# A change to a kernel

A Trainium2 kernel in raw Bass. Each change is traced through the code before it is run; then its result is given, and at the end why.

## The inputs

From the reference program:

~~~python
D_MODEL = 1024
BATCH = 1
SEQ = 512
DEPTH = 2
DEC_BATCH = 8
DEC_SEQ = 8
PAST_LEN = 2048
PAGE_SIZE = 128
N_EVEN = (DEPTH + 1) // 2
N_ODD = DEPTH // 2
ALPHA = (2 * DEPTH) ** 0.25
BETA = (8 * DEPTH) ** -0.25
LN_EPS = 1e-5
RMS_EPS = 1e-6
F32 = jnp.float32
A_WIDTH = D_MODEL // 2
POOL_WINDOWS = (2, 4, 8, 16)
A_GROUPS = len(POOL_WINDOWS)
A_GROUP_DIM = A_WIDTH // A_GROUPS
POOL_BUF = max(POOL_WINDOWS) - 1
B_WIDTH = D_MODEL // 2
B_HEADS = 4
B_HEAD_DIM = B_WIDTH // B_HEADS
CHUNK = 128
EVEN_IN = A_WIDTH + 2 * B_WIDTH
C_WIDTH = D_MODEL // 2
C_HEAD_DIM = 64
C_HEADS = C_WIDTH // C_HEAD_DIM
C_DECAY_LORA = 64
C_ICLR_LORA = 64
C_GATE_LORA = 128
C_COLS = 3 * C_WIDTH + C_DECAY_LORA + C_ICLR_LORA + C_GATE_LORA
RWKV_GN_EPS = 64e-5
D_HEADS = 8
D_NOPE = 64
D_ROPE = 32
D_VDIM = 64
Q_LORA = 256
KV_LORA = 128
D_WIDTH = D_HEADS * D_VDIM
D_COLS = Q_LORA + KV_LORA + D_ROPE
ODD_IN = C_COLS + D_COLS
MLA_SCALE = (D_NOPE + D_ROPE) ** -0.5
ROPE_BASE = 10000.0
~~~

The reference program's inputs, by name, type and shape:

~~~text
x_prompt: float32 [1, 512, 1024]
x_sample: float32 [8, 8, 1024]
state_pool_buf: float32 [1, 8, 15, 512]
state_rwkv: float32 [1, 8, 8, 64, 64]
state_shift: float32 [1, 8, 1, 1792]
cache_ckv: float32 [1, 160, 128, 128]
cache_kpe: float32 [1, 160, 128, 32]
page_table: int32 [8, 16]
ln_g: float32 [2, 2, 1024]
ln_b: float32 [2, 2, 1024]
w_in_even: float32 [1, 1024, 1536]
pool_w: float32 [1, 4, 128, 128]
pool_scale: float32 [1, 512]
sgu_ln_g: float32 [1, 512]
sgu_ln_b: float32 [1, 512]
sgu_w: float32 [1, 4, 128, 128]
sgu_b: float32 [1, 4, 128]
w_out_even: float32 [1, 1024, 1024]
w_in_odd: float32 [1, 1024, 2208]
rwkv_mu: float32 [1, 1792]
rwkv_w0: float32 [1, 512]
rwkv_w2: float32 [1, 64, 512]
rwkv_a0: float32 [1, 512]
rwkv_a2: float32 [1, 64, 512]
rwkv_g2: float32 [1, 128, 512]
rwkv_kk: float32 [1, 512]
rwkv_ka: float32 [1, 512]
rwkv_rk: float32 [1, 512]
rwkv_gn_g: float32 [1, 512]
rwkv_gn_b: float32 [1, 512]
mla_gq: float32 [1, 256]
mla_gkv: float32 [1, 128]
mla_wuq: float32 [1, 256, 768]
mla_wuk: float32 [1, 8, 128, 64]
mla_wuv: float32 [1, 8, 128, 64]
w_out_odd: float32 [1, 1024, 1024]
w_router: float32 [1024, 16]
router_bias: float32 [16]
w_gate: float32 [2, 16, 1024, 256]
w_up: float32 [2, 16, 1024, 256]
w_down: float32 [2, 16, 256, 1024]
~~~

## The kernel

This version passes the check below. Parts that the changes do not touch are left out, as marked.

~~~python
from contextlib import ExitStack
import numpy as np
import concourse.bass as bass
from concourse import mybir
ALU = mybir.AluOpType
ACT = mybir.ActivationFunctionType
AX = mybir.AxisListType
F32 = mybir.dt.float32
P = 128
D_MODEL = 1024
KC = D_MODEL // P
SEQ = 512
DEC_B, DEC_T = 8, 8
NS = DEC_B * DEC_T
T = SEQ + NS
ROWS = [P] * (SEQ // P) + [NS]
NT = len(ROWS)
# ... lines 18 to 33 left out
HD = 64
# ... lines 35 to 38 left out
N_EXP, EPG, NG = 16, 4, 4
# ... lines 40 to 44 left out
BIG = 1e30
SLOT = 2048
NSLOT = 5
def constant_table():
# ... lines 49 to 66 left out
    put("future", np.where(t <= i, 0.0, BIG))
# ... lines 68 to 92 left out
    put("unseen", np.where(seen, 0.0, BIG).reshape(P, -1))
# ... lines 94 to 97 left out
    put("iota", np.tile(np.arange(N_EXP) - float(N_EXP), (P, 1)))
# ... lines 99 to 127 left out
    before = lambda *names: [(name, t - 1, 0) for name in names] if t > 0 else []
    after = lambda *names: halves(t + 1, *names)
# ... lines 130 to 137 left out
    before = lambda *names: [(name, t - 1, 0) for name in names]
# ... lines 139 to 174 left out
FRONT = [("o", 0), ("p", 0), ("o", 1), ("mT", 0), ("p", 1), ("rt", 0), ("o", 2), ("mT", 1), ("p", 2), ("rt", 1),
         ("o", 3), ("mT", 2), ("p", 3), ("rt", 2), ("o", 4), ("p", 4), ("mT", 3), ("pos", 0), ("rt", 3),
         ("mT", 4), ("rt", 4), ("pos", 1)]
EARLY = [("o", 0), ("p", 0), ("o", 1), ("p", 1)]
FRONTS = [FRONT, [("mT", 0), ("o", 2), ("rt", 0)] + FRONT[FRONT.index(("mT", 1)):]]
assert sorted(EARLY + FRONTS[1]) == sorted(FRONT)
BATCHES = [(0, 3), (3, NT)]
C_ORDER = [12, 13, 4, 5, 6, 7, 0, 1, 2, 3, 8, 9, 10, 11]
PREPARE_JOBS = {"c": 2, "decay": 1, "iclr": 2, "norm": 2, "dT": 1, "bonus": 2, "cum": 1}
PREPARE = ([("c", 0), ("rms", 0), ("c", 1), ("ranks", 0), ("rope", 0), ("c", 2), ("iclr", 0), ("iclr", 1), ("decay", 0),
            ("latents", 0), ("c", 3), ("iclr", 2), ("iclr", 3), ("decay", 1), ("decay", 2), ("dT", 0), ("dT", 1), ("dT", 2),
            ("c", 4), ("dT", 3), ("dT", 4), ("decay", 3), ("decay", 4), ("key", 0), ("c", 5), ("key", 1), ("c", 6),
            ("norm", 0), ("key", 2), ("c", 7), ("norm", 1), ("key", 3), ("c", 8), ("norm", 2), ("bon", 0), ("bon", 1),
# ... lines 188 to 191 left out
for layer in range(LAYERS):
# ... lines 193 to 218 left out
def job(name, i=0):
    first, n = JOBS[name]
    assert 0 <= i < n, (name, i)
    return first + i
# ... lines 223 to 238 left out
BLOCKS = []
FIRST_EXPERT_BLOCK = []
BLOCK_AT = {}
def block(key, last_job):
    BLOCK_AT[key] = len(BLOCKS)
    BLOCKS.append((key, last_job))
# ... lines 245 to 248 left out
for layer in range(LAYERS):
    if layer == 1:
        for i, n in enumerate((7, 8, 6, 2, 3, 0, 1, 4, 5)):
            block(("oin", n), job(f"c{C_ORDER.index(2 * n + 1)}", 1) if n < 7 else job(f"dtok{NT - 1}"))
            if i % 3 == 2:
                for _ in range(2):
                    block(("scratch", f"{i}{_}"), None)
# ... lines 256 to 266 left out
LOADED = [n for n, (key, _) in enumerate(BLOCKS) if key[0] != "scratch"]
# ... lines 268 to 279 left out
def pack(spec, width, parts):
    out = np.zeros((P, width), np.float32)
# ... lines 282 to 285 left out
def lay_out(i):
    f = lambda name: np.asarray(i[name])
    rep = lambda a: np.broadcast_to(a.reshape(1, -1), (P, a.size))
# ... lines 289 to 368 left out
def program(nc, A, outs):
    ctx = ExitStack()
    with ctx:
# ... lines 372 to 386 left out
        work = sb("work", WORK)
# ... lines 388 to 436 left out
        logits_ready = sem("logits_ready")
        scores_ready = sem("scores_ready")
# ... lines 439 to 485 left out
        def bank(n, *shape):
            b = banks[n % NBANK]
            if not shape:
                return b[:, :]
            m = int(np.prod(shape))
            names = "abcd"[:len(shape)]
            v = b[:, 0:m]
            if len(shape) > 1:
                v = v.rearrange(f"p ({' '.join(names)}) -> p {' '.join(names)}", **dict(zip(names, shape)))
            return v
# ... lines 496 to 500 left out
        def take(eng, n):
            eng.wait_ge(filled[n % NBANK], n // NBANK + 1)
        def give(ins, n):
            ins.then_inc(emptied[n % NBANK], 1)
        def landed(eng, first, count):
            for n in range(max(first, first + count - NBANK), first + count):
                eng.wait_ge(emptied[n % NBANK], n // NBANK + 1)
# ... lines 508 to 526 left out
        def weights(pe, key):
            n = BLOCK_AT[key]
# ... lines 529 to 533 left out
            def step(ins):
                count[0] += 1
                ins.then_inc(s, 1)
                eng.wait_ge(s, count[0])
# ... lines 538 to 573 left out
        for _ in range(8):
# ... lines 575 to 578 left out
        score, biased, t0, t1, sel, gates, logit, both = g_
# ... lines 580 to 582 left out
        gs, gt, gm = (view(work, o + NT * NG * i, NT, NG) for i in range(3))
        o += 3 * NT * NG
        s1 = view(work, o, NT)
# ... lines 586 to 669 left out
        BG, KG = ([heads(2) for _ in range(2)] for _ in range(2))
        m_ = {k: heads() for k in ("M2", "N4", "M4", "XB", "W", "U", "V", "Q")}
        m_["A"], m_["GV"], m_["N2"], m_["XA"] = AG[:, 0], AG[:, 1], NX[:, 0], NX[:, 1]
        of_tile = [{k: heads() for k in ("Nd", "No", "Md", "G2")} for _ in range(2)]
# ... lines 674 to 679 left out
        E, FT, diag = (by_chunk(heads()) for _ in range(3))
# ... lines 681 to 743 left out
        def _(sp):
# ... lines 745 to 757 left out
            while n < len(BLOCKS):
                key = BLOCKS[n][0]
# ... lines 760 to 766 left out
                if key == ("scratch", 0):
# ... lines 768 to 779 left out
                if key[0] in ("w_gu", "w_down") and n - NSLOT >= FIRST_EXPERT_BLOCK[key[1]]:
                    layer = key[1]
# ... lines 782 to 808 left out
        def _(pool):
            def ln_params(k):
                pool.dma_start(lnp[:, :], A["ln"][k].partition_broadcast(P)).then_inc(ln_loaded, 16)
            def pool_mixture(layer):
                pool.wait_ge(rows_cleared, 16)
                pool.wait_ge(early_rows, layer + 1)
                for tile in range(NT):
                    if tile == BATCHES[1][0]:
# ... lines 817 to 835 left out
            def recurrence():
                pool.wait_ge(scaled_ready, 2 * NT)
                for tile in range(NT):
                    r = ROWS[tile]
                    d = of_tile[tile % 2]
                    for half in range(2):
                        one = c("ident64", r).unsqueeze(1).broadcast_to([r, 4, HD])
                        landed(pool, rec("bA", tile, half), 1)
                        pool.tensor_tensor(d["XA"][0:r, half], one, d["Nd"][0:r, half], ALU.subtract).then_inc(x0_ready, 1)
                    take(pool, rec("kA", tile, 1))
                    for a in (beta, kappa):
                        if tile < SAMPLE:
                            at = a[:, :, tok(tile)].rearrange("p j (c t) -> p j c t", c=2)
                            by = dec[:, :, 2 * tile:2 * tile + 2].unsqueeze(3).broadcast_to([P, 4, 2, CH])
                        else:
                            at = a[:, :, tok(tile)].rearrange("p j (b t) -> p j b t", b=DEC_B)
                            by = decS.unsqueeze(3).broadcast_to([P, 4, DEC_B, DEC_T])
                        pool.tensor_tensor(at, at, by, ALU.mult).then_inc(decayed, 1)
                    if tile < SAMPLE:
                        if tile > 0:
                            landed(pool, rec("EQ", tile - 1, 0), 2)
                        one = c("ident64").unsqueeze(1).unsqueeze(1).broadcast_to([P, 4, 2, HD])
                        by = dec[:, :, 2 * tile:2 * tile + 2].unsqueeze(3).broadcast_to([P, 4, 2, HD])
                        pool.tensor_tensor(diag, one, by, ALU.mult).then_inc(diag_ready, 1)
                    else:
# ... lines 861 to 867 left out
                        by = decS.unsqueeze(3).broadcast_to([P, 4, DEC_B, HD])
# ... lines 869 to 893 left out
            pool.dma_start(xrows[0:N_EXP * P].rearrange("(e p) d -> p e d", p=P), zero.unsqueeze(1).broadcast_to([P, N_EXP, D_MODEL]))\
# ... lines 895 to 918 left out
            kpe_of = kpeT[64:96, 0:SEQ].unsqueeze(1).broadcast_to([D_ROPE, 4, SEQ])
# ... lines 920 to 950 left out
        def _(pe):
# ... lines 952 to 969 left out
            def mixture(layer):
                L = f"{layer}."
                def router_logits(tile):
                    n = job(f"{L}rt{tile}")
# ... lines 974 to 981 left out
                def rows_before(batch):
                    n = job(f"{L}pos{batch}")
                    pos = bank(n, 3, N_EXP)
                    pe.wait_ge(counted, 2 * layer + batch + 1)
                    claim(pe, n)
                    at = work[:, both_at + N_EXP * 3 * batch:both_at + N_EXP * 3 * batch + 3 * N_EXP]
# ... lines 988 to 990 left out
                for kind, at in FRONTS[layer]:
# ... lines 992 to 999 left out
                    elif kind == "rt":
# ... lines 1001 to 1434 left out
            def attention(name, at):
# ... lines 1436 to 1513 left out
                    for b in range(DEC_B):
                        i = pe.matmul(bank(n, 4, NS)[rows[b % 2], b // 2, :], qlatS[:, b].rearrange("p h t -> p (h t)"),
                                      ckvT[:, SEQ:T], start=True, stop=True)
                    done(i, n)
                    claim(pe, n + 1)
                    for b in range(DEC_B):
                        i = pe.matmul(bank(n + 1, 4, NS)[rows[b % 2], b // 2, :], qpeS[0:32, b].rearrange("p h t -> p (h t)"),
                                      kpeT[0:32, SEQ:T], start=True, stop=True, tile_position=(0, HD * (b % 2)))
                    done(i, n + 1)
                elif name == "Sb":
                    for b in (2 * at, 2 * at + 1):
                        pe.wait_ge(keys_loaded[b % NPGB], 16 * (b // NPGB + 1))
                    for half in range(2):
                        for g in (2 * half, 2 * half + 1):
                            claim(pe, n + g)
                            for s, b in enumerate((2 * at, 2 * at + 1)):
                                pe.matmul(bank(n + g)[rows[s], :], qlatS[:, b].rearrange("p h t -> p (h t)"),
                                          kt[b % NPGB][:, 4 * g:4 * g + 4, :], start=True, stop=False)
                        for g in (2 * half, 2 * half + 1):
                            of = slice(32 * g, 32 * g + 32)
                            for s, b in enumerate((2 * at, 2 * at + 1)):
                                i = pe.matmul(bank(n + g)[rows[s], :], qpeS[of, b].rearrange("p h t -> p (h t)"),
                                              kr[b % NPGB][of, :], start=False, stop=True, tile_position=(32 * g, HD * s))
                            done(i, n + g)
                elif name == "Tb":
                    before = job(f"Sb{at}")
                    landed(pe, before, 4)
                    for g in range(5):
                        claim(pe, n + g)
                        for k in range(4 if g < 4 else 0):
                            i = pe.transpose(bank(n + g, 4, P)[:, k, :], sS[:, g, P * k:P * k + P], ident)
                        if g == 4:
                            i = pe.transpose(bank(n + g)[0:NS, 0:P], sOwn, ident)
                        done(i, n + g)
                elif name == "Ob":
                    landed(pe, job(f"Tb{at}"), 5)
                    for b in (2 * at, 2 * at + 1):
                        pe.wait_ge(values_loaded[b % NPGB], 16 * (b // NPGB + 1))
                    claim(pe, n)
                    for k in range(NPG):
                        for s, b in enumerate((2 * at, 2 * at + 1)):
                            pe.matmul(bank(n)[rows[s], 0:P], pTs[:, k, rows[s]], kv[b % NPGB][:, k, :],
                                      start=(k == 0), stop=False)
                    for s in range(2):
                        i = pe.matmul(bank(n)[rows[s], 0:P], pTo[0:NS, rows[s]], ckv[0:NS, NT - 1, :], start=False, stop=True)
                    done(i, n)
                elif name == "oT":
                    landed(pe, job(f"Ob{at}"), 1)
                    claim(pe, n)
                    done(pe.transpose(bank(n)[:, 0:P], oS, ident), n)
                elif name == "1.o":
                    for u in range(N_UNIT if at == 0 else 0):
                        landed(pe, job(f"O{u}"), 1)
                    half_output(1, 0, at)
                elif name == "1.p":
                    half_output(1, 1, at)
                elif name == "ydS":
                    for k in range(DEC_B // 2):
                        landed(pe, job(f"oT{k}"), 1)
                    claim(pe, n)
                    for h in range(NH):
                        i = pe.matmul(bank(n)[rows[h % 2], NS * (h // 2):NS * (h // 2) + NS], wuv[:, HD * h:HD * h + HD],
                                      oTs[:, h].rearrange("p b t -> p (b t)"), start=True, stop=True)
                    done(i, n)
                else:
                    assert False, name
            if LAYERS > 1:
                odd()
                mixture(1)
        @block.scalar
        def _(act):
            step = stepper(act, act_step)
            def copy_xT(name, tile):
                for g in range(2):
                    n = job(name, g)
                    take(act, n)
                    give(act.copy(xT[:, 4 * g:4 * g + 4, tok(tile)], bank(n, 4, P)[:, :, 0:ROWS[tile]]), n)
            def norm(k, tile):
                r = ROWS[tile]
                act.wait_ge(ln_var, NT * k + tile + 1)
# ... lines 1594 to 1601 stand in the diff
                    if (layer, tile) != (1, 0):
                        norm(2 * layer, tile)
                    if tile == 3:
                        router_scores(layer, 0)
                    copy_xT(f"{L}mT{tile}", tile)
                router_scores(layer, 1)
                act.wait_ge(ln_done, (2 * layer + 1) * NT)
                for tile in range(NT):
                    r = ROWS[tile]
                    act.activation(acc[0:r, tile, :], x[0:r, tile, :], ACT.Copy, scale=ALPHA).then_inc(acc_and_gates, 1)
                flag = is_crowded(act, layer)
                with act.If(flag > 0):
                    act.wait_ge(scattered[layer], 32 * NT)
                    for e in range(N_EXP):
                        for m in range(2):
                            for s, (a, nn) in enumerate(SPLITS):
                                n = job(f"{L}e{e}", 4 * m + 2 * s)
                                take(act, n)
                                give(act.activation(hg[:, e % 2, m, a:a + nn], bank(n)[:, 0:nn], ACT.Silu), n)
                    if layer == LAYERS - 1:
                        for tile in range(NT):
                            norm(2 * layer + 1, tile)
                with act.Else():
                    def load_rows(e):
                        act.dma_start(xg[:, e % NXG, :], xrows[P * e:P * e + P, :]).then_inc(xg_loaded[layer][e % NXG], 16)
                    def store_rows(e):
                        landed(act, ejob(layer, e, "D0"), 2)
                        act.dma_start(yrows[P * e:P * e + P, :], yS[:, e % NYS, :]).then_inc(y_stored[layer][e % NYS], 16)
                    act.wait_ge(scattered[layer], 32 * NT)
                    for e in range(NXG):
                        load_rows(e)
                    if layer == LAYERS - 1:
                        act.wait_ge(acc_and_gates, NT * LAYERS)
                        for tile in range(1, NT):
                            r = ROWS[tile]
                            for k in range(2):
                                act.activation(gate_matrix[0:r, tile - 1, k, 0:r], ident[0:r, 0:r], ACT.Copy,
                                               scale=gate2[0:r, tile, k:k + 1]).then_inc(acc_and_gates, 1)
                    for e in range(-1, N_EXP + 1):
                        if e + 1 < N_EXP:
                            n = ejob(layer, e + 1, "T0")
                            take(act, n)
                            give(act.copy(xgT[:, (e + 1) % 2, 0:4, :], bank(n, 4, P)), n)
                        if e > 0:
                            n = ejob(layer, e - 1, "HT")
                            take(act, n)
                            give(act.copy(hTS[:, (e - 1) % 2, :, :], bank(n, 2, P)), n)
                        if 0 <= e < N_EXP:
                            n = ejob(layer, e, "GU")
                            take(act, n)
                            if e > 0:
                                landed(act, ejob(layer, e - 1, "GU"), 1)
                            act.activation(hgS, bank(n)[:, 0:D_EXP], ACT.Silu).then_inc(silu_done[layer], 1)
                            if e + NXG < N_EXP:
                                take(act, ejob(layer, e, "T1"))
                                load_rows(e + NXG)
                            if e > 1:
                                store_rows(e - 2)
                        if e > 0:
                            n = ejob(layer, e - 1, "D0")
                            if e == N_EXP:
                                store_rows(N_EXP - 2)
                            if e - 1 >= NYS:
                                act.wait_ge(y_stored[layer][(e - 1) % NYS], 16 * ((e - 1) // NYS))
                            take(act, n)
                            give(act.copy(yS[:, (e - 1) % NYS, 0:512], bank(n)), n)
                    store_rows(N_EXP - 1)
                    if layer == LAYERS - 1:
                        for tile in range(NT):
                            norm(2 * layer + 1, tile)
            def gate(m):
                for s, (a, nn) in enumerate(HALVES):
                    n = au_job(m, s)
                    take(act, n)
                    give(act.activation(uT[:, m - 4, a:a + nn], bank(n)[:, 0:nn], ACT.Gelu), n)
            def pool_group(g):
                for s, (a, nn) in enumerate(SPLITS):
                    n = job(f"pool{g}", s)
                    take(act, n)
                    give(act.activation(cat[:, g, a:a + nn], bank(n)[:, 0:nn], ACT.Copy, scale=pscale[:, g:g + 1]), n)
# ... lines 1682 to 1714 left out
            def prepare(name, at):
# ... lines 1716 to 1729 left out
                elif name == "decay":
                    r = ROWS[at]
                    landed(act, n, 1)
                    act.activation(ld[at][0:r, :], ld[at][0:r, :], ACT.Sigmoid).then_inc(ld_ready, 1)
                elif name == "iclr":
                    for s, (a, nn) in enumerate(SPLITS):
                        take(act, n + s)
                        give(act.activation(beta[:, at, a:a + nn], bank(n + s)[:, 0:nn], ACT.Sigmoid, bias=a0[:, at:at + 1]),
# ... lines 1738 to 1748 left out
                elif name == "cum":
# ... lines 1750 to 1752 left out
                    if i == 0:
                        act.activation(xs[:, 13, :], xs[:, 13, :], ACT.Sigmoid).then_inc(act_step, 1)
# ... lines 1755 to 1853 left out
                    for g in range(4):
                        give(act.activation(sS[:, g, :], bank(n + g), ACT.Exp, scale=-1.0, bias=peakS,
                                            accum_out=sum5[:, g:g + 1]), n + g)
                elif name == "Tb":
                    if at > 0:
                        take(act, job(f"Ob{at - 1}"))
                    for g in (0, 2, 4):
                        take(act, n + g)
                        if g < 4:
                            give(act.copy(pTs[:, 4 * g:4 * g + 4, :], bank(n + g, 4, P)), n + g)
                        else:
                            give(act.copy(pTo[0:NS], bank(n + g)[0:NS, 0:P]), n + g)
                elif name == "scale":
                    norm(2, at)
                elif name == "oT":
                    take(act, n)
                    for s in range(2):
                        i = act.copy(oTs[:, :, 2 * at + s, :], ofpair(n)[:, s])
                    give(i, n)
            if LAYERS > 1:
                odd()
                mixture(1)
        @block.vector
        def _(dve):
            step = stepper(dve, dve_step)
            def row_stats(k, tile):
                r = ROWS[tile]
                for half in range(2):
                    i = dve.bn_stats(bn6[0:r, tile, half, :], acc[0:r, tile, 512 * half:512 * half + 512])
                step(i)
                step(dve.bn_aggr(mv[0:r, tile, :], bn6[0:r, tile, :, :]))
                dve.tensor_scalar(rstd[0:r, tile:tile + 1], mv[0:r, tile, 1:2], LN_EPS, None, ALU.add).then_inc(ln_var, 1)
            def sum_stats(tile):
                r = ROWS[tile]
                for half in range(2):
                    n = sum_job(tile, half)
                    take(dve, n)
                    i = dve.bn_stats(bn6[0:r, tile, half, :], bank(n)[0:r, :])
                step(i)
                step(dve.bn_aggr(mv[0:r, tile, :], bn6[0:r, tile, :, :]))
                dve.tensor_scalar(rstd[0:r, tile:tile + 1], mv[0:r, tile, 1:2], LN_EPS, None, ALU.add).then_inc(ln_var, 1)
            def center(k, tile):
                r = ROWS[tile]
                dve.wait_ge(ln_loaded, 16 * (k + 1))
                step(dve.scalar_tensor_tensor(x[0:r, tile, :], acc[0:r, tile, :], mv[0:r, tile, 0:1], lnp[0:r, 0:D_MODEL],
                                              ALU.subtract, ALU.mult))
            def center_sum(tile):
                r = ROWS[tile]
                dve.wait_ge(ln_loaded, 16 * 2 * LAYERS)
                for half in range(2):
                    cols = slice(512 * half, 512 * half + 512)
                    i = dve.scalar_tensor_tensor(x[0:r, tile, cols], bank(sum_job(tile, half))[0:r, :], mv[0:r, tile, 0:1],
                                                 lnp[0:r, cols], ALU.subtract, ALU.mult)
                step(i)
            def affine(k, tile):
                r = ROWS[tile]
                one = slice(tile, tile + 1)
                dve.wait_ge(ln_std, NT * k + tile + 1)
                step(dve.reciprocal(rstd[0:r, one], rstd[0:r, one]))
                for half, ready in enumerate((ln_left, ln_done)):
                    cols = slice(512 * half, 512 * half + 512)
                    dve.scalar_tensor_tensor(x[0:r, tile, cols], x[0:r, tile, cols], rstd[0:r, one],
                                             lnp[0:r, D_MODEL + 512 * half:D_MODEL + 512 * half + 512],
                                             ALU.mult, ALU.add).then_inc(ready, 1)
            def add_output(layer, half, tile):
                r = ROWS[tile]
                n = job(f"{layer}.{'op'[half]}{tile}")
                take(dve, n)
                cols = slice(512 * half, 512 * half + 512)
                give(dve.scalar_tensor_tensor(acc[0:r, tile, cols], x[0:r, tile, cols], ALPHA, bank(n)[0:r, :],
                                              ALU.mult, ALU.add), n)
            def norm_output(layer, tile):
                k = 2 * layer
                if (layer, tile) == (1, 0):
                    return
                for half in range(2):
                    if layer == 0 or ("op"[half], tile) not in EARLY:
                        add_output(layer, half, tile)
                for half in range(2):
                    landed(dve, job(f"{layer}.{'op'[half]}{tile}"), 1)
# ... lines 1934 to 1953 stand in the diff
            def route(layer, batch):
                a, b = BATCHES[batch]
                nt = b - a
# ... lines 1957 to 1965 stand in the diff
                both_of = of(t1)[:, :, 0:2 * NG]
                dve.tensor_tensor(hi, pair[:, :, :, 0], pair[:, :, :, 1], ALU.max)
                step(dve.tensor_tensor(both_of, pair[:, :, :, 0], pair[:, :, :, 1], ALU.add))
                hi2 = hi.rearrange("p t (g q) -> p t g q", q=2)
                sum2 = both_of.rearrange("p t (g q) -> p t g q", q=2)
# ... lines 1971 to 1979 stand in the diff
                dve.tensor_tensor(of(both), of(sel), of(t1), ALU.add).then_inc(sel_ready, 1)
                dve.wait_ge(sel_ready, 2 * layer + batch + 1)
                if batch == 0:
                    dve.tensor_copy(earlier[:, 1, :], both[:, 0, :])
                    dve.tensor_tensor(earlier[:, 2, :], both[:, 0, :], both[:, 1, :], ALU.add).then_inc(counted, 1)
                else:
                    dve.tensor_tensor(earlier[:, 1, :], earlier[:, 0, :], both[:, 3, :], ALU.add)
                    dve.tensor_tensor(earlier[NS:P, 2, :], earlier[NS:P, 0, :], both[NS:P, 3, :], ALU.add)
                    step(dve.tensor_tensor(earlier[0:NS, 2, :], earlier[0:NS, 0, :], both[0:NS, 3, :], ALU.add))
                    dve.tensor_tensor(earlier[0:NS, 2, :], earlier[0:NS, 2, :], both[0:NS, 4, :], ALU.add).then_inc(counted, 1)
                step(dve.tensor_tensor(of(gates), of(both), of(score), ALU.mult))
                step(dve.tensor_reduce(s2[:, a:b], of(gates), AX.X, ALU.add))
                step(dve.reciprocal(s2[:, a:b], s2[:, a:b]))
                step(dve.tensor_tensor(of(gates), of(gates), s2[:, a:b].unsqueeze(2).broadcast_to([P, nt, N_EXP]), ALU.mult))
            def assign(layer, batch):
                a, b = BATCHES[batch]
                nt = b - a
                of = lambda v: v[:, a:b]
                n = job(f"{layer}.pos{batch}")
                take(dve, n)
                pos = bank(n, 3, N_EXP)
                base = c("rowbase")
                if batch == 0:
                    give(dve.tensor_tensor(of(t0), pos, base.unsqueeze(1).broadcast_to([P, nt, N_EXP]), ALU.add), n)
                else:
                    dve.tensor_tensor(t0[:, 3], pos[:, 0], base, ALU.add)
                    dve.tensor_tensor(t0[0:NS, 4], pos[0:NS, 1], base[0:NS], ALU.add)
                    give(dve.tensor_reduce(s1[:, 0:1], pos[:, 2], AX.X, ALU.max), n)
                landed(dve, n, 1)
                for k, one in enumerate((sel, t1)):
                    dve.tensor_tensor(of(biased), of(one), of(t0), ALU.mult)
                    step(dve.tensor_tensor(of(one), of(one), of(gates), ALU.mult))
                    dve.tensor_reduce(row[:, a:b, k], of(biased), AX.X, ALU.add)
                    step(dve.tensor_reduce(gate2[:, a:b, k], of(one), AX.X, ALU.add))
                i = dve.tensor_copy(rowi[:, 2 * a:2 * b], row[:, a:b].rearrange("p t k -> p (t k)"))
                if batch == 0:
                    i.then_inc(early_rows, 1)
                    step(dve.tensor_tensor(earlier[:, 0, :], earlier[:, 2, :], both[:, 2, :], ALU.add))
                else:
                    step(dve.tensor_scalar(s1[:, 0:1], s1[:, 0:1], float(P), None, ALU.is_gt))
                    dve.tensor_copy(crowded[0:1, 0:1], s1[0:1, 0:1]).then_inc(rows_ready, 1)
            def mixture(layer):
# ... lines 2022 to 2028 stand in the diff
                norm_output(layer, 2)
                copy_logits(layer, 1)
# ... lines 2031 to 2040 stand in the diff
                flag = is_crowded(dve, layer)
                steps_before = step.count[0]
                with dve.If(flag > 0):
                    for e in range(N_EXP):
                        for m in range(2):
                            for s, (a, nn) in enumerate(SPLITS):
                                n = job(f"{L}e{e}", 4 * m + 2 * s)
                                landed(dve, n, 1)
                                take(dve, n + 1)
                                give(dve.tensor_tensor(hT[:, e % 2, m, a:a + nn], hg[:, e % 2, m, a:a + nn],
                                                       bank(n + 1)[:, 0:nn], ALU.mult), n + 1)
                        for half in range(2):
                            for tile in range(NT):
                                r = ROWS[tile]
                                n = job(f"{L}e{e}", 8 + NT * half + tile)
                                take(dve, n)
                                cols = slice(512 * half, 512 * half + 512)
                                give(dve.scalar_tensor_tensor(acc[0:r, tile, cols], bank(n)[0:r, :], gates[0:r, tile, e:e + 1],
                                                              acc[0:r, tile, cols], ALU.mult, ALU.add), n)
                    landed_all(dve, f"{L}e{N_EXP - 1}")
                    dve.sem_inc(combined, 2 * NT)
                    for tile in range(NT):
                        row_stats(2 * layer + 1, tile)
                        center(2 * layer + 1, tile)
                        affine(2 * layer + 1, tile)
                steps_after = step.count[0]
                step.count[0] = steps_before
                with dve.Else():
                    for e in range(-1, N_EXP + 1):
                        if e + 1 < N_EXP:
                            n = ejob(layer, e + 1, "T1")
                            take(dve, n)
                            give(dve.tensor_copy(xgT[:, (e + 1) % 2, 4:8, :], bank(n, 4, P)), n)
                        if 0 <= e < N_EXP:
                            n = ejob(layer, e, "GU")
                            dve.wait_ge(silu_done[layer], e + 1)
                            give(dve.tensor_tensor(hS[:, e % 2, :], hgS, bank(n)[:, D_EXP:], ALU.mult), n)
                        if e > 0:
                            n = ejob(layer, e - 1, "D1")
                            if e - 1 >= NYS:
                                dve.wait_ge(y_stored[layer][(e - 1) % NYS], 16 * ((e - 1) // NYS))
                            take(dve, n)
                            give(dve.tensor_copy(yS[:, (e - 1) % NYS, 512:], bank(n)), n)
                    landed(dve, ejob(layer, N_EXP - 1, "D1") - NBANK + 1, NBANK)
                    if layer < LAYERS - 1:
                        skipped = (N_EXP * (8 + 2 * NT) - N_EXP * len(SPARSE)) // NBANK
                        for b in range(NBANK):
                            dve.sem_inc(filled[b], skipped)
                            dve.sem_inc(emptied[b], skipped)
                    for s in range(NSLOT):
                        first = FIRST_EXPERT_BLOCK[layer]
                        dve.sem_inc(slot_loaded[s], 16 * sum(1 for j in range(NSLOT, 3 * N_EXP) if (first + j) % NSLOT == s))
                    def add_row(tile, k):
                        r = ROWS[tile]
                        if k == 0:
                            dve.wait_ge(gathered[layer][tile], 32)
                        dve.scalar_tensor_tensor(acc[0:r, tile, :], yg[0:r, tile, k, :], gate2[0:r, tile, k:k + 1],
                                                 acc[0:r, tile, :], ALU.mult, ALU.add).then_inc(combined, 1)
                        dve.wait_ge(combined, 2 * NT * layer + 2 * tile + k + 1)
                    for tile in range(NT):
                        if layer < LAYERS - 1 or tile == 0:
                            add_row(tile, 0)
                            add_row(tile, 1)
                            row_stats(2 * layer + 1, tile)
                            center(2 * layer + 1, tile)
                        else:
                            sum_stats(tile)
                            center_sum(tile)
                        affine(2 * layer + 1, tile)
                assert step.count[0] == steps_after
            dve.memset(aP[:, :, 0:16], 0.0)
            dve.memset(stat[:, :], 0.0)
            dve.memset(vmv, 0.0)
            dve.memset(zero, 0.0)
            step(dve.memset(acc_t[:, :], 0.0))
            dve.memset(aS[:, :, :, 0:1], 0.0).then_inc(cleared, 1)
            dve.wait_ge(buf_loaded, 16)
            dve.wait_ge(cleared, 1)
            dve.tensor_copy(aS[:, :, :, 0:POOL_BUF], bufT).then_inc(buf_in_place, 1)
            dve.wait_ge(buf_in_place, 1)
# ... lines 2121 to 2130 left out
            def pool_windows(g):
                w = WINDOWS[g]
                landed(dve, au_job(g, 0), 2)
                for s, (src, tmp) in enumerate(((aP, sumP), (aS, sumS))):
                    cur = src[:, g]
                    own = cur
                    width = cur.shape[-1]
                    for lev in range(g + 1):
# ... lines 2139 to 2141 left out
                        if s == 0:
                            step(dve.tensor_tensor(new[:, lo:], cur[:, lo:], cur[:, lo - sh:width - sh], ALU.add))
                        else:
                            step(dve.tensor_tensor(new[:, :, lo:], cur[:, :, lo:], cur[:, :, lo - sh:width - sh], ALU.add))
# ... lines 2146 to 2183 left out
            step(dve.tensor_tensor(WT, WT, c("triu").unsqueeze(1).broadcast_to([P, HB, P]), ALU.mult))
            dve.tensor_tensor(WTs[0:NS], WTs[0:NS], c("triu", NS)[:, 0:NS].unsqueeze(1).broadcast_to([NS, HB, NS]),
# ... lines 2186 to 2223 left out
            def prepare(name, at, begin, tail):
# ... lines 2225 to 2284 left out
                elif name == "key":
# ... lines 2286 to 2326 left out
            def recurrence(name, tile, half):
                r, prompt = ROWS[tile], tile < SAMPLE
                d = of_tile[tile % 2]
                mask = lambda k: c(("m" if prompt else "s") + k, r).unsqueeze(1).broadcast_to([r, 4, HD])
# ... lines 2331 to 2412 left out
                elif name == "select":
                    landed(dve, rec("tokV", tile), 1)
                    landed(dve, rec("pt", tile), 1)
                    own = c("ofbatch").unsqueeze(2).broadcast_to([P, DEC_B, HD])
                    for h in range(NH):
                        dve.tensor_tensor(own_of[h], pv[:, h % 2, h // 2, :].unsqueeze(1).broadcast_to([P, DEC_B, HD]), own,
# ... lines 2419 to 2426 left out
            def attention(name, at):
# ... lines 2428 to 2451 left out
                elif name == "S":
                    for hh in range(2):
                        w = 2 * (at % 2) + hh
                        first = BIG
# ... lines 2456 to 2539 left out
~~~

## The check

Each version is built for the chip and then run in the instruction-level simulator with its race detector on. The run must end, and the outputs must be finite and agree with the reference within bounds. A version can fail by a data race, a semaphore race, a deadlock, NaN or inf, wrong values, a read of memory that it has not written, or a refusal by the build. The simulator fills memory that was never written with NaN and refuses most reads of bytes that still belong to an earlier tile.

## Change 1, to the kernel above

~~~diff
--- before.py
+++ after.py
@@ -1594,8 +1594,15 @@
                 act.activation(rstd[0:r, tile:tile + 1], rstd[0:r, tile:tile + 1], ACT.Sqrt).then_inc(ln_std, 1)
             def router_scores(layer, batch):
                 a, b = BATCHES[batch]
-                act.wait_ge(logits_ready, 2 * layer + batch + 1)
-                act.activation(score[:, a:b, :], logit[:, a:b, :], ACT.Sigmoid).then_inc(scores_ready, 1)
+                if batch == 0:
+                    act.wait_ge(logits_ready, layer + 1)
+                    act.activation(score[:, a:b, :], logit[:, a:b, :], ACT.Sigmoid).then_inc(scores_ready, 1)
+                else:
+                    for tile in range(a, b):
+                        r = ROWS[tile]
+                        n = job(f"{layer}.rt{tile}")
+                        take(act, n)
+                        give(act.activation(score[0:r, tile, :], bank(n)[0:r, 0:N_EXP], ACT.Sigmoid), n)
             def mixture(layer):
                 L = f"{layer}."
                 for tile in range(NT):
@@ -1934,20 +1941,20 @@
                 row_stats(k, tile)
                 center(k, tile)
                 affine(k, tile)
-            def first_of(out, key, top, a, b, width):
+            def first_of(out, key, top, a, b, width, op=ALU.is_equal):
                 nt = b - a
                 step(dve.tensor_reduce(top, key, AX.X, ALU.max))
                 step(dve.tensor_tensor(out, key, top.unsqueeze(2).broadcast_to([P, nt, width]), ALU.is_equal))
                 iota = c("iota")[:, 0:width].unsqueeze(1).broadcast_to([P, nt, width])
                 step(dve.tensor_tensor(out, out, iota, ALU.mult))
                 step(dve.tensor_reduce(top, out, AX.X, ALU.min))
-                step(dve.tensor_tensor(out, iota, top.unsqueeze(2).broadcast_to([P, nt, width]), ALU.is_equal))
+                step(dve.tensor_tensor(out, iota, top.unsqueeze(2).broadcast_to([P, nt, width]), op))
             def copy_logits(layer, tile):
                 r = ROWS[tile]
                 n = job(f"{layer}.rt{tile}")
                 take(dve, n)
                 give(dve.tensor_copy(logit[0:r, tile, :], bank(n)[0:r, 0:N_EXP]), n)
-                if tile + 1 in (b for _, b in BATCHES):
+                if tile + 1 == BATCHES[0][1]:
                     landed(dve, n, 1)
                     step(dve.memset(s2[:, 0:1], 0.0))
                     dve.memset(s2[:, 0:1], 0.0).then_inc(logits_ready, 1)
@@ -1957,9 +1964,12 @@
                 of = lambda v: v[:, a:b]
                 wide = lambda v: v.unsqueeze(3).broadcast_to([P, nt, NG, EPG])
                 v4 = lambda v: v[:, a:b].rearrange("p t (g e) -> p t g e", g=NG)
-                dve.wait_ge(scores_ready, 2 * layer + batch + 1)
                 if batch == 0:
+                    dve.wait_ge(scores_ready, layer + 1)
                     dve.wait_ge(router_loaded, 32)
+                else:
+                    for tile in range(a, b):
+                        landed(dve, job(f"{layer}.rt{tile}"), 1)
                 step(dve.tensor_tensor(of(biased), of(score), rbias.unsqueeze(1).broadcast_to([P, nt, N_EXP]), ALU.add))
                 pair = of(biased).rearrange("p t (q e) -> p t q e", e=2)
                 hi = of(t0)[:, :, 0:2 * NG]
@@ -1971,9 +1981,12 @@
                 dve.tensor_tensor(of(gs), hi2[:, :, :, 0], hi2[:, :, :, 1], ALU.add)
                 step(dve.tensor_tensor(of(gt), sum2[:, :, :, 0], sum2[:, :, :, 1], ALU.max))
                 step(dve.tensor_tensor(of(gs), of(gs), of(gt), ALU.max))
-                first_of(of(gm), of(gs), s1[:, a:b], a, b, NG)
-                step(dve.tensor_scalar(of(gt), of(gm), 2 * BIG, -BIG, ALU.mult, ALU.add))
-                step(dve.tensor_tensor(v4(t0), v4(biased), wide(of(gt)), ALU.min))
+                first_of(of(gm), of(gs), s1[:, a:b], a, b, NG, ALU.not_equal)
+                for t in range(a, b):
+                    one = lambda v: v[:, t].rearrange("p (g e) -> p g e", g=NG)
+                    i = dve.scalar_tensor_tensor(one(t0), gm[:, t].unsqueeze(2).broadcast_to([P, NG, EPG]), -BIG, one(biased),
+                                                 ALU.mult, ALU.add)
+                step(i)
                 first_of(of(sel), of(t0), s1[:, a:b], a, b, N_EXP)
                 step(dve.scalar_tensor_tensor(of(t0), of(sel), -2 * BIG, of(t0), ALU.mult, ALU.add))
                 first_of(of(t1), of(t0), s1[:, a:b], a, b, N_EXP)
@@ -2022,7 +2035,6 @@
                 L = f"{layer}."
                 dve.memset(nobody, 0.0)
                 dve.memset(earlier[:, 0, :], 0.0)
-                step(dve.memset(logit[:, NT - 1, :], 0.0))
                 norm_output(layer, 0)
                 norm_output(layer, 1)
                 copy_logits(layer, 0)
@@ -2031,10 +2043,9 @@
                 norm_output(layer, 3)
                 copy_logits(layer, 2)
                 route(layer, 0)
+                step(dve.memset(score[NS:P, NT - 1, :], 0.5))
                 norm_output(layer, 4)
-                copy_logits(layer, 3)
                 assign(layer, 0)
-                copy_logits(layer, 4)
                 route(layer, 1)
                 assign(layer, 1)
                 dve.wait_ge(acc_and_gates, NT * (layer + 1))
~~~

### Trace

1. The hunks in order:
   - ACT `router_scores`: batch 1 now reads banks rt3 and rt4 straight from PSUM, with `take`/`give`. Batch 0 keeps `logits_ready`/`scores_ready`, with count `layer + 1`.
   - `first_of` gains `op` for its last compare.
   - `copy_logits` signals only at tile 2.
   - `route` waits: `scores_ready` for batch 0, `landed` on rt3 and rt4 for batch 1.
   - `route` masking: `gm` becomes the inverse mask, and a per-tile `scalar_tensor_tensor` writes `t0`.
   - DVE `mixture`: the memset of `logit[:, 4]` goes, a memset of `score[64:128, 4]` comes, and `copy_logits` 3 and 4 go.

2. Semaphore counts. `logits_ready` gets one increment per layer, at `tile + 1 == BATCHES[0][1]`, which is 3, so tile 2. Layer 0 gives 1 and layer 1 gives 2. ACT waits for `layer + 1`: 1, then 2. `scores_ready` is incremented once per layer by the batch 0 activation and DVE waits for 1, then 2. Each wait has one producer and one value, so these agree.

3. Does every bank still have exactly one release? rt0, rt1 and rt2 are given by DVE `copy_logits`. rt3 and rt4 are given by ACT only, since `copy_logits(layer, 3)` and `(layer, 4)` are removed. The count per job stays one, and the PE's claims see the same totals on `emptied`.

4. Could the later release stall the PE? FRONT ends mT2, p3, rt2, o4, p4, mT3, pos0, rt3, mT4, rt4, pos1, with mT taking two jobs (`job(name, g)` for g in 0, 1). NBANK is on a left-out line; PSUM has eight banks. With pos0 = n, the jobs are rt3 = n+1, mT4 = n+2 and n+3, rt4 = n+4, pos1 = n+5. With eight banks, they reuse n-7 (mT2), n-6 (p3), n-5 (rt2), n-4 (o4) and n-3 (p4). All of these are released by ACT `copy_xT(mT2)` or by DVE `norm_output(3)`, `copy_logits(2)` and `norm_output(4)`. None needs rt3 released first. Layer 1's list has the same tail, because `FRONTS[1]` keeps everything from `("mT", 1)`.

5. Is there a cycle among the three engines? DVE: `route(0)`, memset, `norm_output(4)`, `assign(0)`, `route(1)`.
   - `norm_output(4)` needs ACT `norm` for tile 4. ACT reaches it after `router_scores(layer, 0)` and `copy_xT(mT3)`, neither of which waits on rt3.
   - `assign(0)` takes pos0, which the PE issues before rt3 and which needs `counted` from `route(0)`.
   - The PE's mT4 needs x of tile 4, from `norm_output(4)`. ACT copies mT4 and then takes rt3 and rt4. rt4 needs that mT4 copy, which is earlier in ACT's stream.
   - DVE `route(1)` waits on ACT's releases only.

   Every wait points backward, so no cycle appears.

6. Is batch 1's score visible to DVE? `give(act.activation(score[0:r, tile, :], ...), n)` raises `emptied` when the activation completes. The Trainium skill's PSUM page says that engine-attached updates fire on completion. `landed(dve, rt, 1)` waits for `n // NBANK + 1` on that bank, for both tiles. The previous job in the bank gives at most `n // NBANK`, and the next one cannot be filled before this release, so no other increment can satisfy the wait. The read of `score[:, 3:5]` is ordered.

7. Who writes all of `score[:, 3:5]`? Tile 3 has r = 128, so ACT covers it. Tile 4 has r = 64, so ACT writes partitions 0 to 63, and DVE's `score[NS:P, NT - 1, :]` writes 64 to 127 with 0.5, the sigmoid of the old zero. That memset is stepped before `route(1)`. The two writers touch disjoint partitions. Start partition 64 with 64 rows matches the existing `earlier[NS:P, 2, :]` operands. The removed `logit[:, 4]` memset leaves no reader: `logit` is now read only for tiles 0 to 2.

8. Can ACT's writes to `score[:, 3:5]` race an older use of `work`? They previously waited on DVE's second `logits_ready`. ACT now has already waited on the first one, at `tile == 3`, which follows DVE's `copy_logits(2)`. DVE's later `route(0)` works only on tiles 0 to 2 of `score`. In layer 1, layer 0's `of(gates)` product that reads `score` lies earlier in DVE's stream, and each such operation is stepped. The ordering stands. The older owners of those bytes are on left-out lines, but batch 0's `score` and `t0` writes happen before the new memset in the same region's program phase.

9. The PSUM operand: ACT reads `bank(n)[0:r, 0:N_EXP]`, fp32, and writes SBUF, which ScalarE may do. DVE no longer touches those banks, so no second engine reads them together.

10. The mask values. `iota` is -16 to -1 (first four: -16 to -13). `out * iota` is negative only at maxima, and the min gives the first one. With `not_equal`, `gm` is 0 for the chosen group and 1 for the others. Then `t0 = gm * -BIG + biased`: the chosen group gives `biased` exactly, the others give -1e30 after rounding. The old form gave min(biased, +1e30) or min(biased, -1e30), the same numbers. Only the `gm` call passes `op`; the `sel` and `t1` calls keep `is_equal`. The following `sel * -2 * BIG + t0` puts the first pick at -2e30, below -1e30, as before.

11. The new instruction's shapes: out, in0 and in1 are [128, 4, 4]; in0 is `gm[:, t]` broadcast over a zero step, and the scalar is an immediate. The lambda `one` uses `t` at once, so late binding does no harm. For batch 0 it runs t = 0, 1, 2 and for batch 1 t = 3, 4. Only the last carries `step(i)`. Do readers see the earlier ones? The Trainium skill calls VectorE a strict FIFO, and the step waits on the last instruction. The writes are on different tiles, and the same idiom is in `row_stats`. `hi`, aliased in `t0`, was last read before two steps, so the overwrite is safe. `gm`'s last write was stepped inside `first_of`.

12. Weighing: no fault is found. `ALU.not_equal` as a name of the enum cannot be confirmed from the printed lines, and is a small build risk. The riskiest new access is DVE's read of `score[:, 3:5]` written by ACT from PSUM; `landed(dve, job(f"{layer}.rt{tile}"), 1)` for both tiles closes it. The forecast is that the version passes.

Verdict before the run: it passes the check (chance of passing: 86 in 100).

### Result

The version passed the check. It also gave the right result on a Trainium2 chip.

## Why change 1 passed

A near version produced NaN or inf:

~~~text
NonfiniteError: work has 1024 nonfinite elements, 25%
~~~

From that version to this one:

~~~diff
--- before.py
+++ after.py
@@ -2036,6 +2036,4 @@
                 dve.memset(nobody, 0.0)
                 dve.memset(earlier[:, 0, :], 0.0)
-                dve.memset(biased[:, NT - 1, :], 0.0)
-                step(dve.memset(score[:, NT - 1, :], 0.0))
                 norm_output(layer, 0)
                 norm_output(layer, 1)
@@ -2046,4 +2044,5 @@
                 copy_logits(layer, 2)
                 route(layer, 0)
+                step(dve.memset(score[NS:P, NT - 1, :], 0.5))
                 norm_output(layer, 4)
                 assign(layer, 0)
~~~

The place most easily broken is the unused half of tile 4. Its rows are 0 to 63, so ACT's `score[0:r, tile, :]` leaves partitions 64 to 127, yet `route(layer, 1)` works on all 128. There it forms `both * score`, sums each row, takes `dve.reciprocal(s2[:, a:b], s2[:, a:b])`, and multiplies `gates` by it. A zero score row makes the sum 0, its reciprocal likely infinite, and 0 times that NaN.

The line that prevents this is `step(dve.memset(score[NS:P, NT - 1, :], 0.5))`: two picks give a sum of 1, as the sigmoid of the old zeroed `logit` did. The step orders it before `route(layer, 1)`, and DVE's `landed` on both `rt` jobs orders ACT's rows.

The near version set `score[:, NT - 1, :]` to 0.0. Its message, "1024 nonfinite elements, 25%", names no instruction. It fits the `gates` product: 64 partitions times 16 experts is 1024, and the operand of 128 times 2 times 16 is 4096, so 25%. The rule comes from the code's division; the message's count supports it.

The trace in hindsight. The forecast was right. Step 7 came nearest: it found that partitions 64 to 127 must be written and that 0.5 equals "the sigmoid of the old zero", but treated this as coverage only. It never followed the value to the row sum and `reciprocal`, so the real risk was not named. Step 12 instead called the ACT to DVE read the riskiest, which `landed` does close.

Step 4 rested on eight banks, as NBANK is left out; step 5's account of what mT4 and rt4 wait for rested on left-out PE lines, and step 8 left older owners open. The pass settles the build's acceptance of `ALU.not_equal`, and the run reported no race or hang.

To carry over. When a change replaces a computed pad value with a memset, follow that value through every later sum and reciprocal: a row written with 0 can be as harmful as an unwritten one.
